# A change to a kernel

A Trainium2 kernel in raw Bass. Each change is traced through the code before it is run; then its result is given, and at the end why.

## The inputs

From the reference program:

~~~python
D_MODEL = 1024
BATCH = 1
SEQ = 1024
DEPTH = 1
DEC_BATCH = 8
DEC_SEQ = 1
PAST_LEN = 4096
PAGE_SIZE = 128
A_HEADS = 4
A_DH = 64
B_HEADS = 4
B_DH = 64
CMP_BLOCK = 64
SEL_BLOCK = 64
TOPK_BLOCKS = 16
WINDOW = 512
C_HEADS = 4
C_DK = 32
C_DV = 64
C_RANK = 16
GLA_TAU = 16.0
GLA_CHUNK = 64
M_HEADS = 4
M_DH = 64
N_BRANCH = 4
BRANCH_W = 256
N_GROUPS = 4
E_PER_GROUP = 4
N_EXPERTS = N_GROUPS * E_PER_GROUP
TOP_IN_GROUP = 2
D_EXPERT = 256
N_BUCKETS = 32
MAX_DIST = 128
QBLK = 128
EPS = 1e-6
BIG = 1e9
N_IN = sum(w for _, w in IN_LAYOUT)
kernel_name = 'hybrid_sb_nsa_gla_hmoe_step'
~~~

The reference program's inputs, by name, type and shape:

~~~text
x_prompt: float32 [1, 1024, 1024]
x_sample: float32 [8, 1, 1024]
mem_prompt: float32 [1, 256, 1024]
cache_sb_k: float32 [1, 320, 128, 4, 64]
cache_sb_v: float32 [1, 320, 128, 4, 64]
cache_nsa_cmp_k: float32 [1, 320, 128, 64]
cache_nsa_cmp_v: float32 [1, 320, 128, 64]
cache_nsa_sel_k: float32 [1, 320, 128, 64]
cache_nsa_sel_v: float32 [1, 320, 128, 64]
cache_nsa_win_k: float32 [1, 8, 512, 64]
cache_nsa_win_v: float32 [1, 8, 512, 64]
state_gla: float32 [1, 8, 4, 32, 64]
cache_mem_k: float32 [1, 8, 256, 4, 64]
cache_mem_v: float32 [1, 8, 256, 4, 64]
page_table: int32 [8, 32]
norm_mix_g: float32 [1, 1024]
norm_ffn_g: float32 [1, 1024]
norm_mem_g: float32 [1, 1024]
w_in: float32 [1, 1024, 6556]
gla_gate_up: float32 [1, 16, 128]
gla_gate_b: float32 [1, 128]
gla_norm_g: float32 [1, 64]
nsa_pe_k: float32 [1, 64, 64]
nsa_pe_v: float32 [1, 64, 64]
nsa_phi_k: float32 [1, 64, 64]
nsa_phi_v: float32 [1, 64, 64]
nsa_qn_g: float32 [1, 64]
nsa_kn_g: float32 [1, 3, 64]
mem_qn_g: float32 [1, 64]
mem_kn_g: float32 [1, 64]
w_mem_kv: float32 [1, 1024, 512]
w_branch: float32 [1, 4, 256, 1024]
w_out: float32 [1, 1024, 1024]
rel_bias: float32 [32, 4]
w_grp: float32 [1, 1024, 4]
b_grp: float32 [1, 4]
w_rt: float32 [1, 1024, 16]
b_rt: float32 [1, 16]
w_eg: float32 [1, 16, 1024, 256]
w_eu: float32 [1, 16, 1024, 256]
w_ed: float32 [1, 16, 256, 1024]
~~~

## The kernel

This version passes the check below. Parts that the changes do not touch are left out, as marked.

~~~python
import math
from contextlib import ExitStack
import numpy as np
import concourse.bass as bass
from concourse import mybir
F32 = mybir.dt.float32
F32R = mybir.dt.float32r
I32 = mybir.dt.int32
U32 = mybir.dt.uint32
ALU = mybir.AluOpType
ACT = mybir.ActivationFunctionType
AX = mybir.AxisListType
D = 1024
KD = D // 128
SEQ = 1024
NT = SEQ // 128
NB = 8
NCOL = SEQ + NB
# ... lines 19 to 47 left out
def shape_constants():
# ... lines 49 to 91 left out
    at, out, cols = {}, [], 0
    for name, v in c.items():
        v = np.broadcast_to(v, (128, v.shape[1])).astype(np.float32)
        at[name] = (cols, v.shape[1])
        cols += v.shape[1]
# ... lines 97 to 126 left out
def build(nc, I, O, consts_at, C_d, OH_d, RO_d, stages):
    ctx = ExitStack()
    with ctx:
# ... lines 130 to 165 left out
        TT = sb("TT", [128, 8, SEQ])
        OT = sb("OT", [128, 8, NCOL])
# ... lines 168 to 170 left out
        small = sb("small", [128, SMALL])
# ... lines 172 to 182 left out
        wmem = TT[:, 0:4, :].rearrange("p a b -> p (a b)").rearrange("p (j n) -> p j n", j=KD)
        early = OT[:, 0:4, :].rearrange("p a b -> p (a b)")
# ... lines 185 to 230 left out
        km8 = TT[0:8, 5, :].rearrange("p (a b) -> p a b", a=8)
        oh8 = TT[0:8, 6, :].rearrange("p (a b) -> p a b", a=8)
        S0s = TT[:, 4, 0:512].rearrange("p (a b) -> p a b", a=8)
        S1s = TT[:, 4, 512:1024].rearrange("p (a b) -> p a b", a=8)
# ... lines 235 to 255 left out
        x_first = [xt, OT[:, 4, 0:SEQ], OT[:, 5, 0:SEQ]]
# ... lines 257 to 270 left out
        def _(sp_e):
# ... lines 272 to 287 left out
            load(TT[0:8, 6, :], C_d[0:8, c_late:c_late + 1024])
# ... lines 289 to 371 left out
        def _(act):
# ... lines 373 to 416 left out
            def tile(i, R, ahead=False, rows=False):
# ... lines 418 to 435 left out
                if i is not None:
                    cols = bass.ds(i * 128, 128)
                    act.wait_ge(qn_tp, m + 1)
                    A(TT[:, 0:8, cols], bank(0, 2).rearrange("p (a b) -> p a b", a=8), ACT.Copy)
# ... lines 440 to 467 left out
                if i is not None:
# ... lines 469 to 482 left out
                    A(OT[:, 4:8, cols], bank(7).rearrange("p (a b) -> p a b", a=4), ACT.Copy).then_inc(ot_evac, 1)
                else:
                    norm(k + 2, 128)
                    act.wait_ge(ot_tp, 1)
                    A(OT[:, 4:6, SEQ:NCOL], bank(7)[:, 0:256].rearrange("p (a b) -> p a b", a=2)[:, :, 0:8],
# ... lines 488 to 499 left out
        def _(dve):
# ... lines 501 to 542 left out
            def normed(i, R):
# ... lines 544 to 547 left out
                for half in range(2):
                    js = slice(4 * half, 4 * half + 4)
# ... lines 550 to 552 left out
            def tile(i, R, ahead=False, rows=False):
# ... lines 554 to 592 left out
                if i is not None:
# ... lines 594 to 597 left out
                    for h in range(4):
                        r = slice(32 * h, 32 * h + 32)
# ... lines 600 to 814 left out
            with pe.Fori(0, NT - 1) as i:
                tile(i, 128, ahead=True)
            tile(NT - 1, 128)
        stage1.close()
        stage_over()
        acur = [late_w]
        def big(*dims, r=128):
            n = int(np.prod(dims))
            v = arena[0:r, acur[0]:acur[0] + n]
            acur[0] += n
            assert acur[0] <= KD * NP1, acur[0]
            if len(dims) == 2:
                return v.rearrange("p (a b) -> p a b", a=dims[0])
            if len(dims) == 3:
                return v.rearrange("p (a b c) -> p a b c", a=dims[0], b=dims[1])
            return v
        bsel = big(NSEL, 4)
        bwin = big(NWIN, 4)
        bcmp = big(64)
        keep = acur[0]
        BS = big(4, SEQ)
        WB = big(4, 640)
        bc = big(30, 4)
        vc01 = big(30, 4)
        kcT = big(16)
        kcr = big(128, r=16)
        kcs = big(64, r=16)
        vcbd = big(256, r=64)
        kn1, kn2 = big(1, r=16), big(1, r=16)
        kn2j = big(64, r=16)
        ind_col = K("ind2", 64)[:, 0:1]
        after_bias = acur[0]
        OH1W = OHC + 128 * (NSEL - 1)
        OH2 = big(128 + 128 * NWIN + 64 + NEAR, r=33)
        near = big(4, NEAR)
        QAbd = [big(2, 2, 128) for _ in range(2)]
        QBbd = [big(2, 2, 128) for _ in range(2)]
        ring_at = acur[0]
        zab = [big(512) for _ in range(2)]
        spu = [big(512) for _ in range(2)]
        Rsum = [big(512) for _ in range(3)]
        au = [big(512) for _ in range(2)]
        cursor[0] = 0
        OH1 = small[0:33, 0:OH1W]
        sB = [tmp(1024) for _ in range(2)]
        pB = [tmp(1024) for _ in range(2)]
        pTB = [tmp(1024) for _ in range(2)]
        nmB = [tmp(1) for _ in range(2)]
        lB = tmp(2, 12)
        cB = tmp(2, 12)
        lcm, pcm, pcT = tmp(4, 16), tmp(4, 16), tmp(128, r=64)
        nmc = tmp(4)
        gB = tmp(NT, 12)
        oBs, oB2, oB3 = tmp(256), tmp(256), tmp(256)
        cursor[0] += 128
        idxf = tmp(NB)
        idx_pt = small[:, cursor[0]:cursor[0] + NB].bitcast(I32)
        idx_c = small[:, cursor[0] + NB:cursor[0] + NB + 9].bitcast(I32)
        cursor[0] += NB + 9
        assert cursor[0] <= SMALL - 1024
        cring = [small[:, 2048 * n:2048 * n + 2048] for n in range(3)]
        cmp_caches = [I[n][0].rearrange("n (s r) d -> (n s) (r d)", r=32) for n in ("cache_nsa_cmp_k", "cache_nsa_cmp_v")]
        NCA = 8
        late_ring = [arena[:, ring_at + 2048 * n:ring_at + 2048 * n + 2048] for n in range(2)]
        cmp_buf = lambda g: cring[g % 3] if g < NCA else late_ring[g % 2]
        cmp_in = [sem(f"cmp_in{n}") for n in range(5)]
        cmp_sem = lambda g: cmp_in[g % 3] if g < NCA else cmp_in[3 + g % 2]
        cmp_turn = lambda g: g // 3 + 1 if g < NCA else (g - NCA) // 2 + 1
        names = ("pt_in", "idx_ready", "cmp_half", "c2_in", "oh_in", "oh2_in", "near_ps", "near_ready", "skew_out", "skew_in", "bias_ps", "bias_used", "bias_ready", "pm_done", "pm_ready", "km2_ready", "kc_done",
                 "kc_sq", "kc_r", "kc_n", "kc_tp", "kc_ready", "bd_zero", "bdA", "bdB", "z_done", "l_ready", "spA_ready",
                 "tri_done", "a_ready", "R_ready", "av_done", "oA_evac", "sc_done",
                 "s_ready", "p_ready2", "pt_tp", "pt_evac", "o_done", "gB_e", "gB_ready", "lc_done", "lc_ready",
                 "pc_exp", "pc_ready", "pc_tp", "pc_evac", "oc2_done", "oB_ready", "o_read", "oc2_read", "oB_tp", "oB_evac", "ch2A", "ch2V",
                 "ch2P")
        S2 = {n: sem(n) for n in names}
        units = [(t, kb) for t in range(NT) for kb in range(t, -1, -1)]
        jobs = [(t, h, kind) for t in range(NT) for kind in (0, 1) for h in range(4)]
        zbank = lambda u: bank((0, 1, 5)[u % 3])
        def span(t, kind):
            n = t + 1 if kind == 0 else min(t + 1, 5)
            return t + 1 - n, n
        stage2 = ExitStack()
        block = stage2.enter_context(nc.Block())
        @block.sync
        def _(sy):
            sy.dma_start(late, C_d[:, c_early:c_late]).then_inc(S2["c2_in"], 16)
            sy.dma_start(OH2, OH_d[:, OH1W:]).then_inc(S2["oh2_in"], 16)
            sy.dma_start(OH1, OH_d[:, 0:OH1W]).then_inc(S2["oh_in"], 16)
            sy.dma_start(idx_c, RO_d).then_inc(S2["pt_in"], 16)
            for s in range(4):
                sy.dma_start(idx_pt[s:128:4, :], I["page_table"].rearrange("b j -> j b")).then_inc(S2["pt_in"], 16)
            sy.wait_ge(S2["near_ready"], 2)
            sy.dma_start(skew_d.ap(), near).then_inc(S2["skew_out"], 16)
            sy.wait_ge(S2["skew_out"], 16)
            sy.dma_start(BS[:, :, 768:1024], bass.AP(skew_d, 127, [[4 * NEAR - 1, 128], [NEAR, 4], [1, 256]]))\
              .then_inc(S2["skew_in"], 16)
        @block.gpsimd
        def _(pool):
            G = nc.gpsimd
            def cmp_gather(g):
                if 3 <= g < NCA or g >= NCA + 2:
                    pool.wait_ge(S2["cmp_half"], 5 * (g - (2 if g < NCA else 1)))
                G.indirect_dma_start(cmp_buf(g), None, cmp_caches[g % 2],
                                     bass.IndirectOffsetOnAxis(ap=idx_all.bitcast(U32)[:, 9 * (g // 2) + 8:9 * (g // 2) + 9], axis=0))\
                 .then_inc(cmp_sem(g), 16)
            def cmp_sum(g):
                x = cmp_buf(g)
                pool.wait_ge(cmp_sem(g), 16 * cmp_turn(g))
                for n, w in enumerate((1024, 512, 256, 128, 64)):
                    dst = x[:, 0:w] if w > 64 else ksum[:, g // 2, g % 2, :]
                    G.tensor_tensor(dst, x[:, 0:w], x[:, w:2 * w], ALU.add).then_inc(S2["cmp_half"], 1)
                    pool.wait_ge(S2["cmp_half"], 5 * g + n + 1)
            CMP_AT = (0, 0, 0, 0, 0, 0, 4, 4)
# ... lines 928 to 933 stand in the diff
                if t >= 2:
                    pool.wait_ge(S2["z_done"], sum(1 for u in units if u[0] <= t - 2))
                for hh in range(2):
                    r = slice(64 * hh, 64 * hh + 64)
                    last = G.tensor_scalar(QAbd[t % 2][r, :, hh, :], TT[r, 0:2, cols], 0.125, None, ALU.mult)
                last.then_inc(S2["bdA"], 1)
                if not t:
# ... lines 941 to 946 stand in the diff
                    pool.wait_ge(S2["idx_ready"], 1)
                    pool.wait_ge(S2["bias_ps"], 1)
                for g0 in range(first, first + CMP_AT[t], 2):
                    for g in (g0, g0 + 1):
                        cmp_gather(g)
                    for g in (g0, g0 + 1):
                        pool.wait_ge(cmp_sem(g), 16 * cmp_turn(g))
                    for g in (g0, g0 + 1):
                        cmp_sum(g)
            for t in range(NT):
                cols = slice(t * 128, t * 128 + 128)
# ... lines 958 to 968 stand in the diff
                        pool.wait_ge(S2["av_done"], len(units))
                        pool.wait_ge(S2["R_ready"], len(units))
                    for g in range(NCA + t if t > 1 else NCA, NCA + t + 1):
                        cmp_gather(g)
                        cmp_sum(g)
        @block.tensor
        def _(pe):
            MM, TR = nc.tensor.matmul, nc.tensor.transpose
            ident = K("ident")
            lookups = [(4 * j, OH1[:, 1856 - 64 * j:1984 - 64 * j]) for j in range(30)]
            lookups += [(120 + 4 * r, OH1[:, OHC + 128 * r:OHC + 128 * r + 128]) for r in range(NSEL - 1)]
            lookups += [(120 + 4 * (NSEL - 1 + r), OH2[:, 128 * r:128 * r + 128]) for r in range(NWIN + 1)]
            def biases(x):
                if x in (2, 4):
                    pe.wait_ge(S2["oh2_in"], 16)
                    if x == 4:
                        pe.wait_ge(S2["near_ready"], 1)
                    o = 128 + 128 * NWIN + 64
                    for n in range(2):
                        h = x - 2 + n
                        last = MM(bank(6 + n)[:, 0:NEAR], tab[:, h:h + 1].broadcast_to([33, 128]), OH2[:, o:o + NEAR], start=True, stop=True)
                    last.then_inc(S2["near_ps"], 1)
                if x == 6:
                    pe.wait_ge(S2["near_ready"], 2)
                    for n in range(2):
                        last = MM(bank(7)[0:64, n:n + 1], pe_kv[:, n, :], ind_col, start=True, stop=True)
                    last.then_inc(S2["pm_done"], 1)
                if x == 7:
                    pe.wait_ge(S2["oh_in"], 16)
                    o = 128 + 128 * NWIN
                    MM(bank(6)[0:4, 320:384], tab[:, :], OH2[:, o:o + 64], start=True, stop=True)
                if 7 <= x < 15:
                    for at, rows in lookups[(x - 7) * 9:(x - 7) * 9 + 9]:
                        last = MM(bank(6)[:, at:at + 4], rows, tab[:, :], start=True, stop=True)
                    if x == 14:
                        last.then_inc(S2["bias_ps"], 1)
                if x == 9:
                    pe.wait_ge(S2["km2_ready"], 1)
                    for n in range(2):
                        last = MM(bank(7)[0:16, 64 * n:64 * n + 64], kmT[:, n, :], phi_kv[:, n, :], start=True, stop=True)
                    last.then_inc(S2["kc_done"], 1)
                if x == 13:
                    pe.wait_ge(S2["kc_n"], 1)
                    TR(bank(7)[:, 128:144], kcr[:, :], ident[0:16, 0:16])
                    MM(bank(7)[0:64, 192:256], K("rep16", 16), kcs[:, :], start=True, stop=True).then_inc(S2["kc_tp"], 1)
            pe.wait_ge(S2["bd_zero"], 1)
            for x in range(len(units) + 3):
                u = x - 1
                if x == 4:
                    pe.wait_ge(S2["c2_in"], 16)
                biases(x)
                if x < len(units):
                    t, kb = units[x]
                    z = zbank(x)
                    pe.wait_ge(S2["bdA"], t + 1)
                    if x >= 3:
                        pe.wait_ge(S2["a_ready"], x - 2)
                    for a in range(2):
                        last = MM(z[:, a * 256:a * 256 + 256], TT[:, 2 + a, kb * 128:kb * 128 + 128],
                                  QAbd[t % 2][:, a, :, :].rearrange("p a b -> p (a b)"), start=(a == 0), stop=False,
                                  skip_group_check=True)
                    if kb == t:
# ... lines 1031 to 1044 left out
                if 0 <= w:
# ... lines 1046 to 1049 left out
                    for h in range(4):
                        a, hh = h // 2, h % 2
                        last = MM(bank(2 + t % 2)[64 * hh:64 * hh + 64, a * 128:a * 128 + 128], VA[:, kb, h * 64:h * 64 + 64],
# ... lines 1053 to 1057 left out
            for j in range(len(jobs) + 3):
                if j < len(jobs):
                    t, h, kind = jobs[j]
                    k0, n = span(t, kind)
                    pe.wait_ge(S2["bdB"], t + 1)
                    if j >= 2:
                        pe.wait_ge(S2["s_ready"], j - 1)
                    for c in range(0, n * 128, 512):
                        w = min(512, n * 128 - c)
                        last = MM(bank(2 * (j % 2), 2)[:, c:c + w], QBbd[t % 2][:, h // 2, h % 2, :],
                                  TT[:, 6 + kind, k0 * 128 + c:k0 * 128 + c + w], start=True, stop=True)
# ... lines 1069 to 1087 left out
                    o = bank(6)[:, (kind * 4 + h) * 64:(kind * 4 + h) * 64 + 64]
                    for b in range(n):
                        last = MM(o, pTB[w % 2][:, b * 128:b * 128 + 128], vals[:, k0 + b, :], start=(b == 0),
                                  stop=(b == n - 1))
                    last.then_inc(S2["o_done"], 1)
                t, step = j // 8, j % 8
                if t >= 1 and step == (4 if t < NT else 2):
                    pe.wait_ge(S2["oB_ready"], t)
                    if t < NT:
                        pe.wait_ge(S2["lc_ready"], t + 1)
                    for a in range(2):
                        last = TR(bank(7)[:, a * 128:a * 128 + 128], oBs[:, a * 128:a * 128 + 128], ident)
                    last.then_inc(S2["oB_tp"], 1)
                if t < NT and step == 3:
                    if t:
                        pe.wait_ge(S2["oc2_read"], t)
                    for h in range(4):
                        last = MM(bank(7)[:, h * 16:h * 16 + 16], QBbd[t % 2][:, h // 2, h % 2, :], kcT, start=True, stop=True)
                    last.then_inc(S2["lc_done"], 1)
                if t < NT and step == 5:
                    pe.wait_ge(S2["pc_ready"], t + 1)
                    if t:
                        pe.wait_ge(S2["oB_evac"], t)
                    TR(bank(7)[0:64, 64:192], pcm.rearrange("p a b -> p (a b)"), ident).then_inc(S2["pc_tp"], 1)
                if t < NT and step == 7:
                    pe.wait_ge(S2["pc_evac"], t + 1)
                    MM(bank(7)[:, 192:448], pcT, vcbd, start=True, stop=True).then_inc(S2["oc2_done"], 1)
        @block.scalar
        def _(act):
            A = nc.scalar.activation
            chain = Chain(act, S2["ch2A"])
            nc.scalar.preload_act_table_set("natural_log_exp_and_others")
            A(gB[:, :, :], NGt[:, :, :], ACT.Exp, scale=-1.0).then_inc(S2["gB_e"], 1)
            for u in range(len(units) + 2):
                if u == 10:
                    act.wait_ge(S2["kc_done"], 1)
                    chain(A(kn2j, bank(7)[0:16, 0:64], ACT.Square, accum_out=kn1[:, :]))
                    chain(A(kn2[:, :], kn1[:, :], ACT.Ln, bias=eps[0:16, :], scale=1.0 / 64))
                    A(kn2[:, :], kn2[:, :], ACT.Exp, scale=-0.5).then_inc(S2["kc_r"], 1)
                if u < len(units):
                    z, buf = zbank(u), zab[u % 2]
                    act.wait_ge(S2["z_done"], u + 1)
                    if u >= 2:
                        act.wait_ge(S2["spA_ready"], u - 1)
                    chain(A(buf, z, ACT.Abs))
                    chain(A(buf, buf, ACT.Exp, scale=-1.0))
                    A(buf, buf, ACT.Ln, bias=one[:, :]).then_inc(S2["l_ready"], 1)
                v = u - 1
                if 0 <= v < len(units):
                    act.wait_ge(S2["tri_done"], v + 1)
                    if v >= 2:
                        act.wait_ge(S2["av_done"], v - 1)
                    A(au[v % 2], zbank(v), ACT.Exp).then_inc(S2["a_ready"], 1)
                w = u - 2
                if 0 <= w and units[w][1] == 0:
                    t = units[w][0]
                    act.wait_ge(S2["av_done"], w + 1)
                    A(OT[:, 0:2, t * 128:t * 128 + 128], bank(2 + t % 2)[:, 0:256].rearrange("p (a b) -> p a b", a=2),
                      ACT.Copy).then_inc(S2["oA_evac"], 1)
            for j in range(len(jobs) + 3):
                v = j - 2
                if 0 <= v < len(jobs):
                    t, h, kind = jobs[v]
                    n = span(t, kind)[1]
                    act.wait_ge(S2["pt_tp"], v + 1)
                    if v >= 2:
                        act.wait_ge(S2["o_done"], v - 1)
                    A(pTB[v % 2][:, 0:n * 128], bank(4, 2)[:, 0:n * 128], ACT.Copy).then_inc(S2["pt_evac"], 1)
                if j < len(jobs):
                    t, h, kind = jobs[j]
                    k0, n = span(t, kind)
                    act.wait_ge(S2["s_ready"], j + 1)
                    if j >= 2:
                        act.wait_ge(S2["pt_tp"], j - 1)
                    if j % 8 == 0 and t >= 2:
                        act.wait_ge(S2["oB_ready"], t - 1)
                    A(pB[j % 2][:, 0:n * 128], sB[j % 2][:, 0:n * 128], ACT.Exp, bias=nmB[j % 2],
                      accum_out=lB[:, t % 2, 4 + kind * 4 + h:5 + kind * 4 + h]).then_inc(S2["p_ready2"], 1)
                t, step = j // 8, j % 8
                if t >= 1 and step == (4 if t < NT else 2):
                    act.wait_ge(S2["oB_tp"], t)
                    A(OT[:, 2:4, (t - 1) * 128:t * 128], bank(7)[:, 0:256].rearrange("p (a b) -> p a b", a=2),
                      ACT.Copy).then_inc(S2["oB_evac"], 1)
                if t < NT and step == 3:
                    act.wait_ge(S2["lc_ready"], t + 1)
                    A(pcm, lcm, ACT.Exp).then_inc(S2["pc_exp"], 1)
                if t < NT and step == 5:
                    act.wait_ge(S2["pc_tp"], t + 1)
                    A(pcT, bank(7)[0:64, 64:192], ACT.Copy).then_inc(S2["pc_evac"], 1)
        @block.vector
        def _(dve):
            V = nc.vector
            chain = Chain(dve, S2["ch2V"])
            dve.wait_ge(S2["pt_in"], 80)
            chain(V.tensor_scalar(idxf, idx_pt, 32.0, None, ALU.mult))
            for b in range(NB):
                last = V.tensor_scalar(idx_all[:, 9 * b:9 * b + 8], idx_c[:, 0:8], idxf[:, b:b + 1], None, ALU.add)
            chain(last)
            chain(V.tensor_scalar(idxf, idx_pt, 4.0, None, ALU.mult))
            for b in range(NB):
                last = V.tensor_scalar(idx_all[:, 9 * b + 8:9 * b + 9], idx_c[:, 8:9], idxf[:, b:b + 1], None, ALU.add)
            last.then_inc(S2["idx_ready"], 1)
            dve.wait_ge(S2["gB_e"], 1)
            chain(V.tensor_scalar(gB[:, :, :], gB[:, :, :], 1.0, None, ALU.add))
            chain(V.reciprocal(gB[:, :, :], gB[:, :, :]))
            def biases(u):
                if u in (2, 4):
                    n = u // 2
                    dve.wait_ge(S2["near_ps"], n)
                    V.tensor_copy(near[:, u - 2:u, :], PS[:, 3072:4096].rearrange("p (h x) -> p h x", h=2)[:, :, 0:NEAR]).then_inc(S2["near_ready"], 1)
                if u == 7:
                    dve.wait_ge(S2["pm_done"], 1)
                    chain(V.tensor_copy(pe_mean[:, :], bank(7)[0:64, 0:2]))
                    for n in range(2):
                        last = V.tensor_scalar(kmT[:, n, :], kmT[:, n, :], pe_mean[:, n:n + 1], None, ALU.add)
                    last.then_inc(S2["km2_ready"], 1)
                if u == 11:
                    dve.wait_ge(S2["kc_r"], 1)
                    V.tensor_copy(kcs[:, :], bank(7)[0:16, 64:128])
                    chain(V.scalar_tensor_tensor(kcr[:, 0:64], bank(7)[0:16, 0:64], kn2[:, :], kn_cmp[0:16, :], ALU.mult, ALU.mult))
                    V.tensor_copy(kcr[:, 64:128], kcr[:, 0:64]).then_inc(S2["kc_n"], 1)
                if u == 14:
                    dve.wait_ge(S2["kc_tp"], 1)
                    V.tensor_copy(kcT[:, :], bank(7)[:, 128:144])
                    V.tensor_tensor(vcbd.rearrange("p (a b) -> p a b", a=4), bank(7)[0:64, None, 192:256].broadcast_to([64, 4, 64]),
                                    K("cbd", 64).rearrange("p (a b) -> p a b", a=4), ALU.mult).then_inc(S2["kc_ready"], 1)
                if u == 16:
                    dve.wait_ge(S2["bias_ps"], 1)
                    chain(V.tensor_copy(bc[:, :, :], bank(6)[:, 0:120].rearrange("p (a b) -> p a b", b=4)))
                    V.tensor_scalar(vc01[:, :, :], bc[:, :, :], -1e29, None, ALU.is_gt)
                    V.tensor_copy(bsel[:, :, :], bank(6)[:, 120:120 + 4 * NSEL].rearrange("p (a b) -> p a b", b=4))
                    V.tensor_copy(bwin[:, :, :], bank(6)[:, 120 + 4 * NSEL:120 + 4 * (NSEL + NWIN)].rearrange("p (a b) -> p a b", b=4))
                    V.tensor_copy(bcmp[0:4, :], bank(6)[0:4, 320:384]).then_inc(S2["bias_ready"], 1)
                if u == 18:
                    dve.wait_ge(S2["skew_in"], 16)
                    chain(V.tensor_copy(BS[:, :, 0:768], BS[:, :, 768:769].broadcast_to([128, 4, 768])))
                if u == 20:
                    chain(V.tensor_copy(WB[:, :, :], BS[:, :, 384:1024]))
                    chain(V.tensor_tensor(WB[:, :, 0:128], WB[:, :, 0:128], K("winneg")[:, None, :].broadcast_to([128, 4, 128]), ALU.add))
            for u in range(len(units) + 2):
                if u == 7:
                    dve.wait_ge(S2["c2_in"], 16)
                biases(u)
                if u < len(units):
                    t, kb = units[u]
                    dve.wait_ge(S2["l_ready"], u + 1)
                    if u >= 2:
                        dve.wait_ge(S2["tri_done"], u - 1)
                    V.scalar_tensor_tensor(spu[u % 2], zbank(u), 0.0, zab[u % 2], ALU.max, ALU.add)\
                        .then_inc(S2["spA_ready"], 1)
                    dve.wait_ge(S2["spA_ready"], u + 1)
                    if kb == t:
                        V.tensor_copy(Rsum[u % 3], spu[u % 2]).then_inc(S2["R_ready"], 1)
                    else:
                        dve.wait_ge(S2["R_ready"], u)
                        V.tensor_tensor(Rsum[u % 3], Rsum[(u - 1) % 3], spu[u % 2], ALU.add).then_inc(S2["R_ready"], 1)
            dve.wait_ge(S2["bias_ready"], 1)
            def heads(ap):
                return ap.rearrange("p (a b) -> p a b", b=64)
            for j in range(len(jobs) + 3):
                if j < len(jobs):
                    t, h, kind = jobs[j]
                    k0, n = span(t, kind)
                    dve.wait_ge(S2["sc_done"], j + 1)
                    if j >= 2:
                        dve.wait_ge(S2["p_ready2"], j - 1)
                    strip = BS[:, h, 1024 - n * 128:1024] if kind == 0 or t < 4 else WB[:, h, :]
                    chain(V.tensor_tensor(sB[j % 2][:, 0:n * 128], bank(2 * (j % 2), 2)[:, 0:n * 128], strip, ALU.add))
                    V.tensor_reduce(nmB[j % 2], sB[j % 2][:, 0:n * 128], AX.X, ALU.max, negate=True).then_inc(S2["s_ready"], 1)
                t, step = j // 8, j % 8
                if step == 2 and t >= 1:
                    T = t - 1
                    dve.wait_ge(S2["p_ready2"], 8 * t)
                    chain(V.tensor_scalar(cB[:, T % 2, :], lB[:, T % 2, :], 1e-30, None, ALU.max))
                    chain(V.reciprocal(cB[:, T % 2, :], cB[:, T % 2, :]))
                    chain(V.tensor_tensor(cB[:, T % 2, :].rearrange("p (b h) -> p b h", b=3),
                                          cB[:, T % 2, :].rearrange("p (b h) -> p b h", b=3),
                                          gB[:, T, :].rearrange("p (h b) -> p b h", b=3), ALU.mult))
                    weight = lambda n: cB[:, T % 2, 4 * n:4 * n + 4][:, :, None].broadcast_to([128, 4, 64])
                    dve.wait_ge(S2["o_done"], 8 * t)
                    if T:
                        dve.wait_ge(S2["oB_tp"], T)
                    V.tensor_tensor(heads(oBs), heads(bank(6)[:, 0:256]), weight(1), ALU.mult)
                    V.tensor_tensor(heads(oB2), heads(bank(6)[:, 256:512]), weight(2), ALU.mult).then_inc(S2["o_read"], 1)
                    dve.wait_ge(S2["oc2_done"], t)
                    V.tensor_tensor(heads(oB3), heads(bank(7)[:, 192:448]), weight(0), ALU.mult).then_inc(S2["oc2_read"], 1)
                    dve.wait_ge(S2["o_read"], t)
                    chain(V.tensor_tensor(oBs, oBs, oB2, ALU.add))
                    dve.wait_ge(S2["oc2_read"], t)
                    V.tensor_tensor(oBs, oBs, oB3, ALU.add).then_inc(S2["oB_ready"], 1)
                if t < NT and step == 3:
                    dve.wait_ge(S2["lc_done"], t + 1)
                    if t:
                        dve.wait_ge(S2["pc_tp"], t)
                    j0 = 14 - 2 * t
                    chain(V.tensor_tensor(lcm, bank(7)[:, 0:64].rearrange("p (a b) -> p a b", a=4),
                                          bc[:, j0:j0 + 16, :].rearrange("p j h -> p h j"), ALU.add))
                    chain(V.tensor_reduce(nmc, lcm, AX.X, ALU.max))
                    V.tensor_tensor(lcm, lcm, nmc[:, :, None].broadcast_to([128, 4, 16]), ALU.subtract)\
                        .then_inc(S2["lc_ready"], 1)
                if t < NT and step == 4:
                    dve.wait_ge(S2["pc_exp"], t + 1)
                    j0 = 14 - 2 * t
                    chain(V.tensor_tensor(pcm, pcm, vc01[:, j0:j0 + 16, :].rearrange("p j h -> p h j"), ALU.mult))
                    V.tensor_reduce(lB[:, t % 2, 0:4], pcm, AX.X, ALU.add).then_inc(S2["pc_ready"], 1)
        stage2.close()
        stage_over()
        acur[0] = keep
        NR, NKR, NVR, NKT = 32, 3, 5, 5
        tpool = [TT[:, :, :].rearrange("p a b -> p (a b)"), 0]
        def tt(*dims, r=128):
            n = int(np.prod(dims))
            v = tpool[0][0:r, tpool[1]:tpool[1] + n]
            tpool[1] += n
            assert tpool[1] <= 8 * SEQ, tpool[1]
            return v if len(dims) == 1 else v.rearrange("p (a b) -> p a b", a=dims[0])
        Ks = [big(NSEL, 64) for _ in range(NKR)]
        Vs = [big(NSEL, 64) for _ in range(NVR)]
        Vs += [Ks[b % NKR] for b in range(NVR, NB)]
        WV = [tt(NWIN, 64) for _ in range(NVR)]
        MV = [tt(2, 256) for _ in range(NVR)]
        WK = [tt(NWIN, 64) for _ in range(2)]
# ... lines 1310 to 1391 left out
        def _(pool):
            G = nc.gpsimd
            for x in Ks + Vs[0:NVR]:
                G.memset(x[:, NR, :], 0.0)
            for x in WK + WV[0:NVR]:
                G.memset(x[:, 4, :], 0.0)
            G.memset(OT[:, 0:2, SEQ:NCOL], 0.0)
            G.memset(qpair, 0.0).then_inc(S3["zeroS"], 1)
            pool.wait_ge(S3["zeroS"], 1)
            def gather(dst, n, b, s):
                G.indirect_dma_start(dst[:, 0:NR, :].rearrange("p a b -> p (a b)"), None, sel_caches[n],
# ... lines 1403 to 1418 left out
        def _(pe):
# ... lines 1420 to 1509 left out
            for g in range(2):
# ... lines 1511 to 1513 left out
                four = [(b, slice(32 * (b % 4), 32 * (b % 4) + 4)) for b in range(4 * g, 4 * g + 4)]
# ... lines 1515 to 1535 left out
        def _(act):
# ... lines 1537 to 1550 left out
            def rows(b, g):
# ... lines 1552 to 1555 left out
                r, w = (slice(32 * (b % 4), 32 * (b % 4) + 8), 512) if g < NKT - 1 else (slice(32 * (b % 4), 32 * (b % 4) + 4), 128)
# ... lines 1557 to 1562 left out
            for n in range(2):
                r = slice(64 * n, 64 * n + 64)
# ... lines 1565 to 1583 left out
            for g in range(2):
                act.wait_ge(S3["samT_done"], g + 1)
                turned_rows = bank((0, 3)[g])[:, 0:256].rearrange("p (n j x h) -> p n h j x", n=2, j=4, h=4)
                for hh in range(2):
                    r = slice(64 * hh, 64 * hh + 64)
                    for n, at in enumerate((2, 6)):
                        A(OT[r, at:at + 2, SEQ + 4 * g:SEQ + 4 * g + 4], turned_rows[r, n, hh::2, :, 0], ACT.Copy)
# ... lines 1591 to 1707 left out
            for g in range(2):
                dve.wait_ge(S3["AB_done"], g + 1)
                for n in range(2):
                    V.tensor_copy(orows[:, 2 * g, n, :], bank(5 + 2 * g)[:, 0:64])
                chain(V.tensor_tensor(om4[:, g, :], bank((6, 1)[g])[:, 0:256], K("blk128"), ALU.mult))
                chain(V.tensor_reduce(orows[:, 2 * g + 1, 0, :], om4[:, g, :].rearrange("p (h d) -> p d h", h=4), AX.X, ALU.add))
                V.tensor_copy(orows[:, 2 * g + 1, 1, :], orows[:, 2 * g + 1, 0, :]).then_inc(S3["orow_ready"], 1)
        stageS.close()
        stage_over()
        first_stages.close()
        stage3 = ExitStack()
        def split_part(name, shape):
            return stage3.enter_context(nc.sbuf_tensor(name, shape, F32R))
        def sb3(name, shape):
            return stage3.enter_context(nc.sbuf_tensor(name, shape, F32))
        TC = NCOL // 3
        S0 = SEQ - 2 * TC
        hTh, hTl = split_part("rows_high", [128, KD, NCOL]), split_part("rows_low", [128, KD, NCOL])
        whigh = [split_part(f"gate_high{n}", [128, KD, 128]) for n in range(2)]
        wlow = [split_part(f"gate_low{n}", [128, KD, 128]) for n in range(2)]
        wgate = [sb3(f"gate{n}", [128, KD, 128]) for n in range(2)]
        c3 = sb3("c3", [128, 640])
        strict3, restart3, blk128 = c3[:, 0:128], c3[:, 128:384], c3[:, 384:640]
        om = sb3("om", [128, 256])
        wout = TT[:, :, :]
        wout_d = I["w_out"][0].rearrange("(k p) n -> p k n", p=128)
        flatT = TT[:, :, :].rearrange("p a b -> p (a b)")
        kring = [flatT[:, 1024 * n:1024 * n + 1024] for n in range(3)]
        vring = [flatT[:, 3072 + 1024 * n:4096 + 1024 * n] for n in range(3)]
        zAs = [flatT[:, 6144 + 256 * n:6400 + 256 * n] for n in range(2)]
        aAs = [flatT[:, 6656 + 256 * n:6912 + 256 * n] for n in range(2)]
        by_head3 = lambda v: v.rearrange("p (b h r) -> p b h r", b=2, h=4)
        by_row3 = lambda v: v.rearrange("p (g r) -> p g r", r=32)
        qA = [flatT[:, 7168 + 512 * n:7680 + 512 * n] for n in range(2)]
        cursor[0] = 0
        mT = tmp(KD, NCOL)
        hT = mT
        wbr = [tmp(2, 128) for _ in range(2)]
        sgm = [tmp(TC) for _ in range(2)]
        mtmp = tmp(TC)
        labA = tmp(256)
        Csuf = labA
        sg0s, oaT = tmp(KD, NB), tmp(2, NB)
        PARTS = ((0, 0, 4), (0, 4, 8), (1, 0, 8), (2, 0, 8))
        hT_in = [sem(f"hT_in{c}") for c in range(4)]
        gate_in = [sem(f"gate_in{n}") for n in range(2)]
        k_in, v_in = ([sem(f"{x}_page_in{n}") for n in range(3)] for x in "kv")
        q_in = [sem(f"q_in{n}") for n in range(2)]
        (gu_done, sg_ready, mrg_done, mtmp_ready, xhigh_ready, xlow_ready, whigh_ready, wlow_ready, c3_in, kA_used, vA_used, z_ready,
         lab_ready, suf_ready, X_done, w_ready, aA_ready, om_ready, oT_done, oaT_ready, w0_in, U0_done, ps_zero, wout0_in, chV3, chA3) = (
            sem("gates_" + n) for n in ("gu_done", "sg_ready", "mrg_done", "mtmp_ready", "xhigh_ready", "xlow_ready", "whigh_ready", "wlow_ready",
                             "c3_in", "kA_used", "vA_used", "z_ready", "lab_ready", "suf_ready", "X_done", "w_ready", "aA_ready", "om_ready",
                             "oT_done", "oaT_ready", "w0_in", "U0_done", "ps_zero", "wout0_in", "chV3", "chA3"))
        f32 = lambda v: v.bitcast(F32)
        br_d = I["w_branch"][0].rearrange("n (a p) d -> n p a d", p=128)
        sbk = I["cache_sb_k"][0].rearrange("n (s r) h d -> (n s) (r h d)", r=4)
        sbv = I["cache_sb_v"][0].rearrange("n (s r) h d -> (n s) (r h d)", r=4)
        NU = 96
        FIRST_V = 22
        LOGS, WEIGHTS = (18, 36, 54, 72), (21, 39, 57, 75)
        k_unit = lambda g: g * 72 // 64
# ... lines 1769 to 1775 stand in the diff
            def load(w):
                j, n = w // 4, w % 4
                if w >= 2:
                    sy.wait_ge(gu_done, 3 * (w - 1))
                sy.dma_start(wgate[w % 2][:, :, :], W1_d[:, :, NP1 + n * D + j * 128:NP1 + n * D + j * 128 + 128]).then_inc(gate_in[w % 2], 16)
                sy.dma_start(wbr[w % 2], br_d[n][:, :, j * 128:j * 128 + 128]).then_inc(gate_in[w % 2], 16)
            def queries(i):
                if i >= 2:
                    sy.wait_ge(kA_used, 16 * (i - 1))
                for b in range(2):
                    sy.dma_start(qA[i % 2][:, 256 * b:256 * b + 256], srow_d[2 * i + b:2 * i + b + 1, RQA:RQA + 256].broadcast_to([128, 256]))\
                      .then_inc(q_in[i % 2], 16)
            load(0)
            for n, (c, k0, k1) in enumerate(PARTS):
                cols = slice(c * TC, min(c * TC + TC, SEQ))
                sy.dma_start(hT[:, k0:k1, cols], hT_d[:, k0:k1, cols]).then_inc(hT_in[n], 16)
            queries(0)
            load(1)
            for n, name in enumerate(("strict3", "restart3", "blk128")):
                a, w = consts_at[name]
                dst = (strict3, restart3, blk128)[n]
                sy.dma_start(dst, C_d[:, a:a + w]).then_inc(c3_in, 16)
            queries(1)
            for w in range(2, 4 * KD):
                load(w)
                if w in (8, 14):
                    queries(2 + (w == 14))
            sy.wait_ge(kA_used, 64)
            sy.dma_start(wout[:, 0:3, :], wout_d[:, 0:3, :]).then_inc(wout0_in, 16)
            for a in range(2):
                sy.wait_ge(wlow_ready, 4 * KD - 1 + a)
                sy.dma_start(wgate[a][:, :, :].rearrange("p a b -> p (a b)"), I["w_branch"][0, 0, a * 128:a * 128 + 128, :]).then_inc(w0_in, 16)
            sy.wait_ge(wout0_in, 16)
        @block.gpsimd
        def _(pool):
            G = nc.gpsimd
            def keys(g):
                if g >= 3:
                    pool.wait_ge(kA_used, g - 2)
                G.indirect_dma_start(kring[g % 3], None, sbk, bass.IndirectOffsetOnAxis(
                    ap=idx_all.bitcast(U32)[:, 9 * (g // 8) + g % 8:9 * (g // 8) + g % 8 + 1], axis=0)).then_inc(k_in[g % 3], 16)
            def values(g):
                if g >= 3:
                    pool.wait_ge(vA_used, g - 2)
                G.indirect_dma_start(vring[g % 3], None, sbv, bass.IndirectOffsetOnAxis(
                    ap=idx_all.bitcast(U32)[:, 9 * (g // 8) + g % 8:9 * (g // 8) + g % 8 + 1], axis=0)).then_inc(v_in[g % 3], 16)
            pool.wait_ge(hT_in[1], 16)
            order = [(k_unit(g - 3), 0, g) for g in range(64)] + [(v_unit(g - 3), 1, g) for g in range(64)]
            for _, kind, g in sorted(order):
                (values if kind else keys)(g)
        @block.tensor
        def _(pe):
            MM = nc.tensor.matmul
            sums = [0]
            def values(g):
                b, c = g // 8, g % 8
                pe.wait_ge(v_in[g % 3], 16 * (g // 3 + 1))
                if c == 0:
                    pe.wait_ge(aA_ready, b // 2 + 1)
                    if b >= 2:
                        pe.wait_ge(om_ready, b - 1)
# ... lines 1837 to 1851 left out
            for u in range(NU):
# ... lines 1853 to 1861 left out
                cols = slice(c * TC, c * TC + TC)
                G, U = bank(u % 3)[:, 0:TC], bank(3 + u % 2)[:, 0:TC]
                for k in range(KD):
                    if u == 0 and k == 4:
                        pe.wait_ge(xlow_ready, 2)
                    MM(G, H[:, k, :], hTh[:, k, cols], start=(k == 0), stop=False)
                    MM(G, H[:, k, :], hTl[:, k, cols], start=False, stop=False)
                    MM(G, L[:, k, :], hTh[:, k, cols], start=False, stop=(k == KD - 1))
                if u >= 2:
                    pe.wait_ge(mrg_done, u - 1)
                for a in range(2):
                    last = MM(U, wbr[w % 2][:, a, :], OT[:, 2 * n + a, cols], start=(a == 0), stop=(a == 1))
# ... lines 1874 to 1876 left out
                for b in column_at[u]:
# ... lines 1878 to 1892 left out
        def _(act):
# ... lines 1894 to 1900 left out
            for n, (c, k0, k1) in enumerate(PARTS):
                act.wait_ge(hT_in[n], 16 if c < 2 else 17)
                cols = slice(c * TC, c * TC + TC)
                nc.scalar.copy(hTh[:, k0:k1, cols], hT[:, k0:k1, cols]).then_inc(xhigh_ready, 1)
            for u in range(NU):
# ... lines 1906 to 1934 left out
        def _(dve):
# ... lines 1936 to 1975 left out
            for n, (c, k0, k1) in enumerate(PARTS):
                cols = slice(c * TC, c * TC + TC)
                dve.wait_ge(xhigh_ready, n + 1)
                V.tensor_tensor(hTl[:, k0:k1, cols], hT[:, k0:k1, cols], f32(hTh[:, k0:k1, cols]), ALU.subtract).then_inc(xlow_ready, 1)
            dve.wait_ge(xlow_ready, 4)
            later = 0
            for u in range(NU):
                w, c = u // 3, u % 3
                j, n = w // 4, w % 4
                U = bank(3 + u % 2)[:, 0:TC]
                dst = mT[:, j:j + 1, c * TC:c * TC + TC]
                for b in column_at[u]:
# ... lines 1988 to 2008 left out
            dve.wait_ge(sg_ready, NU)
            chain(V.tensor_tensor(sg0s[:, :, :], sg0s[:, :, :], bank(7)[:, 64:128].rearrange("p (j b) -> p j b", j=KD), ALU.mult))
            dve.wait_ge(mrg_done, NU)
# ... lines 2012 to 2025 left out
        tT = OT
# ... lines 2027 to 2043 left out
        before = tmp(128)
# ... lines 2045 to 2056 left out
        rowA = TT[:, :, :].rearrange("p a b -> p (a b)")[:, 0:2 * NTS * 128].rearrange("p (n r) -> p n r", r=128)
# ... lines 2058 to 2063 left out
        C_ = lambda t: slice(t * 128, t * 128 + R_(t))
# ... lines 2065 to 2262 left out
        flatTT = TT[:, :, :].rearrange("p a b -> p (a b)")
        flatOT = OT[:, :, :].rearrange("p a b -> p (a b)")
# ... lines 2265 to 2305 left out
        def _(pool):
            G = nc.gpsimd
# ... lines 2308 to 2313 left out
            def gather(dst, src, idx, s, limit=None):
                skip = {} if limit is None else dict(bounds_check=limit, oob_is_err=False)
                G.indirect_dma_start(dst, None, src, bass.IndirectOffsetOnAxis(ap=idx.bitcast(U32), axis=0), **skip).then_inc(s, 16)
            def slot(q, n, first=False):
# ... lines 2318 to 2320 left out
                G.tensor_copy(idx5[n][:, None, :], slotI[:, bass.ds(q * 4 + n, 1), :]).then_inc(S5["idx_set"], 1)
# ... lines 2322 to 2487 left out
    arrays.update(shape_table=table, distance_table=distance_onehots(), row_table=row_offsets())
# ... lines 2489 to 2494 left out
~~~

## The check

Each version is built for the chip and then run in the instruction-level simulator with its race detector on. The run must end, and the outputs must be finite and agree with the reference within bounds. A version can fail by a data race, a semaphore race, a deadlock, NaN or inf, wrong values, a read of memory that it has not written, or a refusal by the build. The simulator fills memory that was never written with NaN and refuses most reads of bytes that still belong to an earlier tile.

## Change 1, to the kernel above

~~~diff
--- before.py
+++ after.py
@@ -928,6 +928,11 @@
             def off_diagonal(b):
                 G.memset(b[64:128, :, 0, :], 0.0)
                 return G.memset(b[0:64, :, 1, :], 0.0)
+            def query_blocks(t):
+                for hh in range(2):
+                    r = slice(64 * hh, 64 * hh + 64)
+                    last = G.tensor_copy(QBbd[t % 2][r, :, hh, :], TT[r, 4:6, t * 128:t * 128 + 128])
+                last.then_inc(S2["bdB"], 1)
             off_diagonal(QAbd[0]).then_inc(S2["bd_zero"], 1)
             for t in range(NT):
                 cols = slice(t * 128, t * 128 + 128)
@@ -941,6 +946,9 @@
                     for b in (QAbd[1], QBbd[0], QBbd[1]):
                         last = off_diagonal(b)
                     last.then_inc(S2["bd_zero"], 1)
+                if t == 1:
+                    for t2 in range(2):
+                        query_blocks(t2)
                 first = sum(CMP_AT[0:t])
                 if CMP_AT[t]:
                     pool.wait_ge(S2["bdA"], t + 1)
@@ -958,11 +966,7 @@
                 if t >= 2:
                     pool.wait_ge(S2["sc_done"], 8 * (t - 1))
                     pool.wait_ge(S2["lc_done"], t - 1)
-                for a in range(2):
-                    for hh in range(2):
-                        r = slice(64 * hh, 64 * hh + 64)
-                        last = G.tensor_copy(QBbd[t % 2][r, a, hh, :], TT[r, 4 + a, cols])
-                last.then_inc(S2["bdB"], 1)
+                    query_blocks(t)
                 if t:
                     pool.wait_ge(S2["bdB"], t + 1)
                     if t == 1:
@@ -1769,7 +1773,7 @@
         v_unit = lambda g: FIRST_V + g * 72 // 64
         keys_at = {u: [g for g in range(64) if k_unit(g) == u] for u in range(NU)}
         values_at = {u: [g for g in range(64) if v_unit(g) == u] for u in range(NU)}
-        column_at = {u: [b for b in range(NB) if v_unit(8 * b + 7) + 1 == u] for u in range(NU)}
+        column_at = {u: [b for b in range(NB) if v_unit(8 * b + 7) + 2 == u] for u in range(NU)}
         block = stage3.enter_context(nc.Block())
         @block.sync
         def _(sy):
~~~

### Trace

1. The diff, in order.
 - Stage 2, Pool: new helper `query_blocks(t)`, with two `G.tensor_copy` from `TT[r, 4:6, ...]` to `QBbd[t % 2][r, :, hh, :]`, then `bdB` +1.
 - First Pool loop at t == 1: calls `query_blocks(0)` and `query_blocks(1)`.
 - Second Pool loop: the four copies and the `bdB` increment on every t are replaced by `query_blocks(t)` under `if t >= 2`.
 - Stage 3: `column_at` moves from `v_unit(8 * b + 7) + 1` to `+ 2`.

2. Helper operands. For hh = 0, r = 0:64, source `TT[0:64, 4:6, 128 columns]` is [64, 2, 128]; destination `QBbd[..][0:64, :, 0, :]` is [64, 2, 128]. For hh = 1 the same holds on partitions 64:128. Both operands are in SBUF, so the Trainium skill's GPSIMD reference raises no PSUM objection. Two copies cover the same bytes as the four did. Shapes and engine are legal.

3. Who writes TT rows 4 and 5 first? Stage 1 evacuates `TT[:, 0:8, cols]`, and `stage1.close()` and `stage_over()` stand before stage 2. In the printed stage 2 lines nothing writes TT. Reading them at t == 1 gets the same data as before.

4. Are the zero halves safe from the moved copies? At t = 0, `off_diagonal` clears `[64:128, :, 0, :]` and `[0:64, :, 1, :]`; the copies write `[0:64, :, 0, :]` and `[64:128, :, 1, :]`. They are disjoint. The order towards PE is kept: the increments of `bdB` are on later Pool instructions, and each Q7 core handles its own 16 partitions in order, with completion taken over all eight cores. QBbd lies before `ring_at`, so `late_ring`, `zab` and the others do not alias it.

5. Semaphore counts of `bdB`. At t == 1: 1, then 2. Second loop: t = 0 adds nothing; t = 1 waits for 2, already met; t = 2 waits `sc_done` >= 8 and `lc_done` >= 1, adds to 3 and waits for 3; t = 7 waits `sc_done` >= 48, adds to 8. PE waits `bdB` >= t + 1 for each job. The copy for t = 2 reuses QBbd[0] after the eight jobs of t = 0 and after `lc_done` 1. Counts and reuse close, and no wait cycle appears here.

6. What did the first `bdB` order besides the copies? Formerly it came in the second Pool loop, after every `cmp_gather` and `cmp_sum` of the first loop. `CMP_AT = (0, 0, 0, 0, 0, 0, 4, 4)` places g = 0..3 at t = 6 and g = 4..7 at t = 7. `cmp_sum(7)` ends with `pool.wait_ge(S2["cmp_half"], 40)`. So PE's first job implied that all eight ring entries had been summed.

7. Which bytes do those entries use? `cring[n] = small[:, 2048 * n:2048 * n + 2048]`, that is columns 0:2048, 2048:4096 and 4096:6144. After `cursor[0] = 0`, the `tmp` calls give sB two buffers of 1024 (0:2048), pB two (2048:4096) and pTB two (4096:6144). These are the same bytes. (`tmp` itself is left out; the cursor lines around it, which slice `small` at `cursor[0]`, fix its base.) At t = 7: g = 4 uses cring[1], g = 5 cring[2], g = 6 cring[0], g = 7 cring[1].

8. Question: can DVE write sB while Pool still uses cring[0] for g = 6? Follow the new order.
 - Pool, t = 7: increments `bdA` to 8, then issues the gathers and sums for g = 4..7.
 - PE: `bdA` >= 8 lets it start the eight units of t = 7. Its waits in printed lines are then `a_ready`, fed by Activation. It runs through the units and reaches `for j`, where `pe.wait_ge(S2["bdB"], 1)` has been met since Pool's t == 1. Job 0 writes bank(0, 2), and `sc_done` is raised in left-out lines.
 - DVE, job 0: waits `bias_ready` (given at u = 16) and `sc_done` >= 1, then `V.tensor_tensor(sB[0][:, 0:128], ...)` writes small columns 0:128. Its wait on `p_ready2` starts at j = 2.
 - Pool, g = 6: the gather DMA writes small 0:2048, and `cmp_sum` reads and overwrites columns 0:1024 by halves.
 No printed wait between PE, Activation or DVE names `cmp_half`, `cmp_in` or `bdB` >= 3 before the jobs of t = 2. The DVE stage is printed in full.

9. Does some other path order them? Pool's waits at t = 6 and 7 are on `z_done`, `bdA`, `cmp_sm` turns and `cmp_half`; these hold Pool behind others, never others behind the sums. (The DMA semaphore is `cmp_sem`, corrected.) The other direction would need Pool's g = 6 gather to wait for DVE, and none does. PE's next gate of use is `bdB` >= 3, at job 16; before that come 16 jobs writing sB[0], sB[1], pB[0], pB[1], and pTB, with 128 columns for t = 0 and 256 for t = 1. Activation's exp into `pB[0]` at 2048 meets cring[1] for g = 4 and g = 7; its copy into `pTB[0]` at 4096 meets cring[2] for g = 5. All are unordered accesses. The Trainium skill's overview states that engines run in parallel and that unsynced access to the same memory is a real hazard.

10. Late gathers: g >= 8 stand behind `av_done` and `R_ready` of all units, in the second loop at t == 1, as before. `late_ring` overlies `zab`, `spu`, `Rsum` and `au`; those waits are kept. This closes.

11. `column_at`: v_unit(8b + 7) = 22 + 9b + 7, so column b moves from unit 30 + 9b to 31 + 9b: 31 for b = 0, 58 for b = 3, 94 for b = 7, below NU = 96. v_unit(8(b + 1)) = 31 + 9b, so column b shares its unit with the first values of b + 1. Those wait for `om_ready` >= b, given by column b - 1 nine units earlier, so no cycle is seen there. For b = 0 to 7 every column still occurs once. The bodies are partly left out; the printed lines show no fault.

12. Weighing. Counts, operands and zero halves hold. The moved `bdB` loses the edge that kept the first 16 jobs of branch B behind the sums of g = 4..7, which share small[:, 0:6144]. A detector working from order finds it whether or not the times overlap; wrong sums could follow only where they do. The forecast is a data race on `small`, between Pool's gather or sum and the sB, pB or pTB writes.

Verdict before the run: it fails with a data race (chance of passing: 6 in 100).

### Result

The version failed with a data race.

~~~text
RaceCondition: Single-core race (core 0)
WRITE(small) without proper synchronization with prior op READ(small) which is Pool instruction #117, but this WRITE is only synchronized with Pool instructions through #98.
Prior Instruction I-1616 :  PL TensorTensor wait:S[cmp_half]>=34 out=[dt.float32@small_set+9600:[[10240, 128], [1, 64]]] in=[dt.float32@small_set:[[10240, 128], [1, 64]], dt.float32@small_set+64:[[10240, 128], [1, 64]]] op=AluOpType.add  update:S[cmp_half]++1
Current Instruction I-4477 : DVE TensorTensor wait:S[sc_done]>=1 out=[dt.float32@small_set:[[10240, 128], [1, 128]]] in=[dt.float32@PS_set:[[4096, 128], [1, 128]], dt.float32@arena_set+2904:[[19680, 128], [1, 128]]] op=AluOpType.add  update:S[ch2V]++1
~~~

## Trying a fix

Steps 6 to 9 found this fault: the message's DVE write at `sc_done` >= 1 is job 0's `sB[0]`, and Pool #117 is a `cmp_sum` add, unordered since the early `bdB`. PE must wait for all 40 `cmp_half` increments before job 0; that gate covers sB, pB and pTB.

~~~diff
--- before.py
+++ after.py
@@ -1065,4 +1065,6 @@
                     k0, n = span(t, kind)
                     pe.wait_ge(S2["bdB"], t + 1)
+                    if j == 0:
+                        pe.wait_ge(S2["cmp_half"], 5 * NCA)
                     if j >= 2:
                         pe.wait_ge(S2["s_ready"], j - 1)
~~~

Count 40 is reached in Pool's first loop, which needs no branch B job, so no wait cycle appears. Increments 41 and up follow the counted ones on Pool. DVE and Activation inherit the order through `sc_done` and `s_ready`, and the early query copies stay. The remaining risk is a hidden fault in the shifted `column_at`, whose bodies are partly left out; its printed counts close, so a pass is likely. Chance of passing: 89 in 100.

The patched version passed the check.

The pass confirms that ordering job 0 behind all eight sums removes the race, in the simulator only, as the patched version was not run on a chip. The lines in which PE raises `sc_done` and `pt_tp` are left out, so that the order reaches DVE and Activation rests on the pass and not on printed code. "PE must wait" is false: a DVE wait for 40 beside its `bias_ready` wait would also cover `pB` and `pTB` through `s_ready`. The patch adds more order than needed, and gives up the overlap of PE's scores for jobs 0 and 1 with the last sums.

## Why change 1 failed

The rule comes from the message and the code: a write needs a wait that covers the earlier read of its bytes when another engine made that read, as here Pool and DVE. Before the change, `bdB` first rose after Pool's first loop, and that order alone kept branch B's writes to `small` behind the sums of g = 4 to 7. The sums of g = 0 to 3 end before `bdA` reaches 8, which PE's units of t = 7 still wait for.

A chip could be harmed too: the overview page calls unsynced concurrent access to the same memory a real hazard, and here sums or scores could be overwritten when the times overlap.

The trace in hindsight. Step 8 decided it, resting on steps 6 and 7, and names the reported pair: g = 6 against DVE's job 0.

Step 4 is false in "each Q7 core handles its own 16 partitions": cores count from the operand's start, so both 64-partition copies use cores 0 to 3. The completion order it needed still holds.

Step 8's "reads and overwrites columns 0:1024" is false for the reads: the first addition reads 0:2048 and writes 0:1024.

The base of `tmp` in step 7 was inferred past left-out lines; the message's `small_set` offset 0 confirms it for `sB[0]`. Step 9's list of Pool's waits at t = 6 and 7 is incomplete: it omits `idx_ready` and `bias_ps`, which also only hold Pool back, so its conclusion stands. Step 11 rested partly on left-out bodies. The patched version keeps `+ 2` and the early copies, and its pass settles both doubts for the simulator.

To carry over. When a semaphore increment is moved ahead of other work on its engine, list everything its old position implied had finished, and check whether the consumers it releases read or overwrite that work's buffers with no other wait that covers it.
